# A change to a kernel

A Trainium2 kernel in raw Bass. Each change is traced through the code before it is run; then its result is given, and at the end why.

## The inputs

From the reference program:

~~~python
D_MODEL = 1024
BATCH = 1
SEQ = 512
DEPTH = 1
CHUNK = 64
N_PREV_CHUNKS = 8
BAND_CHUNKS = N_PREV_CHUNKS + 1
N_HEADS = 16
HEAD_DIM = 64
D_ATTN = N_HEADS * HEAD_DIM
D_CONV = D_MODEL
CONV_WIDTH = 3
MAX_REL = 256
D_FF = 4 * D_MODEL
N_BRANCHES = 2
EPS = 1e-6
NEG_INF = -1e30
DEPTH_2 = 2
F32 = jnp.float32
N_MIXERS = 4
GRID_W = 64
MEM_LEN = 256
NORM_EPS = 1e-6
ATT_HEADS = 16
ATT_KV_HEADS = 4
ATT_HEAD_DIM = D_MODEL // ATT_HEADS
ATT_Q_W = ATT_HEADS * ATT_HEAD_DIM
ATT_KV_W = ATT_KV_HEADS * ATT_HEAD_DIM
ROPE_THETA = 10000.0
WINDOW = 128
ATT_BLOCK = 128
NA_ROWS_MAX = 8
NA_COLS = 16
NA_QCOLS = 16
NA_KCOLS = NA_QCOLS + NA_COLS
X_HEADS = 4
X_HEAD_DIM = 128
X_W = X_HEADS * X_HEAD_DIM
HG_KEY_DIM = 128
HG_HEADS = D_MODEL // HG_KEY_DIM
HG_VAL_DIM = D_MODEL // HG_HEADS
HG_W = HG_HEADS * HG_KEY_DIM
HG_CHUNK = 16
SSM_INNER = 2 * D_MODEL
SSM_HEAD_DIM = 64
SSM_HEADS = SSM_INNER // SSM_HEAD_DIM
SSM_GROUPS = 8
SSM_HEADS_PER_GROUP = SSM_HEADS // SSM_GROUPS
def setup_inputs(seed=0):
    out = dict(first_inputs(seed))
    for name, value in second_inputs(seed + 1).items():
        if name != "x":
            out[name + "_2"] = value
    return out
def setup_inputs(seed=0):
    import zlib
    import numpy as np
    out = dict(_drawn_inputs(seed))
    spreads = {}
    factors = {'q_norm_g': 8.0,
     'k_norm_g': 8.0,
     'conv_b': 4.901,
     'b_gate': 8.0,
     'mem_norm_g_2': 4.602,
     'a_sink_2': 8.0,
     'b_lb_logits_2': 60.632,
     'ffn_conv_b_2': 4.283,
     'b_norm_g_2': 8.0}
    for name, (base, spread) in spreads.items():
        noise = np.random.default_rng([zlib.crc32(name.encode()), seed]).standard_normal(out[name].shape)
        drawn = base * np.exp(spread * noise) if base else spread * noise
        out[name] = jnp.asarray(drawn.astype(out[name].dtype))
    for name, factor in factors.items():
        out[name] = (out[name] * factor).astype(out[name].dtype)
    return out
~~~

## The kernel

This version passes the check below. Parts that the changes do not touch are left out, as marked.

~~~python
import itertools
from contextlib import ExitStack
import numpy as np
import concourse.bass as bass
from concourse import mybir
F32 = mybir.dt.float32
F32R = mybir.dt.float32r
ALU = mybir.AluOpType
ACT = mybir.ActivationFunctionType
P = 128
T = 512
D = 1024
DT = D // P
BLOCKS = T // P
# ... lines 15 to 19 left out
BANKS = 4
# ... lines 21 to 26 left out
MEM = 256
# ... lines 28 to 34 left out
PLACED = {"conv": [0, 1] * 12, "a_in": [1, 2, 3, 0, 6, 1, 2, 3, 0, 1, 2, 3, 0, 1, 0, 1],
          "memk0": [0, 1, 0, 1], "memv0": [0, 1], "memk1": [0, 1, 0, 1], "memv1": [0, 1], "last1": [4, 5, 6, 7]}
WIDE = {"up0": (6,), "ffn_in0": (4, 5, 6), "ffn_in1": (4, 5, 6), "a_out": (4,), "b_in": (6, 5), "b_out": (4,)}
# ... lines 38 to 74 left out
        self.slots = cbs * kt // SLOT_TILES
# ... lines 76 to 83 left out
def place_accumulators(stages, names):
    last, turn = {}, 0
    for name in names:
        st = stages[name]
        st.banks, st.before = [], []
        for c in range(MEM // P if name.startswith("memv") else st.cbs):
            extra = BANKS <= c < BANKS + len(WIDE.get(name, ()))
            if extra:
                bank = WIDE[name][c - BANKS]
            elif name in PLACED:
                bank = PLACED[name][c]
            else:
                bank = turn % BANKS
# ... lines 97 to 104 left out
    def wait(self):
        if self.last is not None:
            self.eng.wait_ge(*self.last)
    def __call__(self, ins, sem=None):
        sem = self.own if sem is None else sem
# ... lines 110 to 117 left out
        self.first, self.tiles, self.second = first, tiles, second
    def __getitem__(self, index):
        _, k, cols = index
        return self.first[:, k, cols] if k < self.tiles else self.second[:, k - self.tiles, cols]
class Unit:
    def __init__(self, q, k, width, bias, scale, sink, v, out_part, out_cols, last, dst, bank, blocks, at=0, heads_bias=None):
        self.q, self.k, self.width, self.bias, self.scale, self.sink = q, k, width, bias, scale, sink
        self.first = 3 * P - width if sink else 0
        self.v, self.out_part, self.out_cols, self.last, self.dst = v, out_part, out_cols, last, dst
        self.heads_bias, self.bank, self.at, self.blocks = heads_bias, bank, at, blocks
def build(nc, stream, x_in, mem_in, consts_in, rope_in, params_in, masks_in, ext_in, out):
    stages = {}
# ... lines 130 to 138 left out
    with ExitStack() as ctx:
        def sem(name):
            return ctx.enter_context(nc.semaphore(name))
        KB = 1024
# ... lines 143 to 148 left out
        x_res = sb("x_res", [DT, T], 48 * KB)
# ... lines 150 to 152 left out
        at = 96 * KB + -(-4 * CONST_W // 32) * 32
# ... lines 154 to 167 left out
        at = (at + 511) // 512 * 512
# ... lines 169 to 176 left out
        def ar(name, shape, kb, dtype=F32):
            return sb(name, shape, arena + int(kb * KB), dtype)
# ... lines 179 to 238 left out
        def const(name, n=P):
            c = CONST_COLS[name]
            return consts[:, c:c + n]
        def param(name, i=0):
            c = PARAM_COLS[name]
            return params[:, c + i:c + i + 1]
        acc = [ctx.enter_context(nc.psum_tensor(f"acc{i}", [P, T], F32)) for i in range(BANKS)]
        ps_s = [ctx.enter_context(nc.psum_tensor(f"ps_s{i}", [P, T], F32)) for i in range(2)]
        ps_t = ctx.enter_context(nc.psum_tensor("ps_t", [P, T], F32))
        ps_o = ctx.enter_context(nc.psum_tensor("ps_o", [P, T], F32))
# ... lines 249 to 261 left out
        split_made = sem("split_made")
# ... lines 263 to 265 left out
        place_accumulators(stages, [name for name, _, _ in STAGES if name not in TOKENS])
        banks = [*acc, *ps_s, ps_o, ps_t]
        SCORE_BANKS = [4, 5, 2, 3]
# ... lines 269 to 304 left out
        v_ready = sem("v_ready")
        rope_half = sem("rope_half")
        s_ready = sem("s_ready")
        s_used = sem("s_used")
        p_ready = sem("p_ready")
        pn_ready = sem("pn_ready")
        pt_made = sem("pt_made")
        pt_ready = sem("pt_ready")
# ... lines 313 to 318 stand in the diff
        last_pre = sem("last_pre")
        last_root = sem("last_root")
        last_rstd = sem("last_rstd")
        last_scaled = [sem(f"last_scaled{i}") for i in range(2)]
        last_turned = sem("last_turned")
        last_x = sem("last_x")
        eps_made = sem("eps_made")
# ... lines 326 to 353 left out
        for pair in range(HEADS // 2):
            for t, parity in itertools.product(range(BLOCKS), range(2)):
                h, off = 2 * pair + parity, HEAD_DIM * parity
                cols, last = slice(t * P, (t + 1) * P), parity == 1 and t == BLOCKS - 1
                units1.append(Unit(
# ... lines 359 to 362 left out
                    bank=SCORE_BANKS[2 * (t % 2) + parity], blocks=range(t + 1), heads_bias=(h, t == 0)))
# ... lines 364 to 366 left out
                units_win.append(Unit(
                    q=q_win[off:off + HEAD_DIM, pair, cols], k=k_win[off:off + HEAD_DIM, kv // 2, lo * P:hi * P],
                    width=(hi - lo) * P, bias=consts[:, m:m + (hi - lo) * P], scale=1.0, sink=(param("sink", h), small["neg_sink"][:, h:h + 1], h),
                    v=[v_win[:, b, kv * HEAD_DIM:(kv + 1) * HEAD_DIM] for b in range(lo, hi)],
                    out_part=off, out_cols=(t * P, (t + 1) * P), last=last, dst=o2[:, pair, :],
                    bank=SCORE_BANKS[2 * (t % 2) + parity], blocks=range(lo, hi)))
        for layer in range(2):
            for h in range(X_HEADS):
                for t in range(BLOCKS):
                    units_x[layer].append(Unit(
                        q=xq[:, h, t * P:(t + 1) * P], k=mem_k[layer][:, h, :], width=MEM, bias=small["zero"][:].to_broadcast([P, MEM]),
                        scale=float(P) ** -0.5, sink=None, v=[mem_v[layer][:, b, h * P:(h + 1) * P] for b in range(MEM // P)],
                        out_part=0, out_cols=(t * P, (t + 1) * P), last=t == BLOCKS - 1,
                        dst=o2[:, h + (0 if layer else DT), :], bank=SCORE_BANKS[t // 2], blocks=range(MEM // P), at=t % 2 * MEM))
# ... lines 381 to 394 left out
        after = lambda turn_: turn_ + (turn_ % TURN != TURN - 1)
# ... lines 396 to 401 left out
        TOKEN_BANKS = [0, 1, 2, 3, 4, 5, 6, 0, 1, 2, 3, 4, 5, 6, 0, 1, 2, 3, 4, 5, 7, 6, 0, 1]
        token_bank = [banks[i] for i in TOKEN_BANKS]
        def token_free(i):
            before = [j for j in range(i) if TOKEN_BANKS[j] == TOKEN_BANKS[i]]
            return (stages[TOKENS[before[-1] // BLOCKS]].free, before[-1] % BLOCKS + 1) if before else None
        def token_made(i):
            g, b = divmod(i, BLOCKS)
# ... lines 409 to 414 stand in the diff
        ACT_SLOTS = range(stages["b_in"].first_slot + 11, stages["b_out"].first_slot + 7)
        block = ctx.enter_context(nc.Block())
        @block.sync
        def _(sp):
            sp.dma_start(w_raw[:, 0, :], stream[0]).then_inc(loaded[0], 16)
            for i, part in enumerate(map(slice, X_CUTS[:-1], X_CUTS[1:])):
                sp.dma_start(x_res[:, part, :], x_in[:, part, :]).then_inc(x_loaded[i], 16)
            sp.dma_start(w_raw[:, 1, :], stream[1]).then_inc(loaded[1], 16)
            sp.dma_start(consts[:], consts_in).then_inc(small_in, 16)
            for s in range(2, RING):
                sp.dma_start(w_raw[:, s, :], stream[s]).then_inc(loaded[s], 16)
            sp.dma_start(masks_f32[:], masks_in).then_inc(masks_loaded, 16)
            with sp.Fori(1, n_slots // RING, 1) as it:
                for s in range(RING):
                    sp.wait_ge(slot_done, it * RING + (s + 1 - RING))
                    sp.dma_start(w_raw[:, s, :], stream[bass.ds(it * RING + s, 1)].rearrange("a p n -> p (a n)"))\
                        .then_inc(loaded[s], 16)
# ... lines 432 to 438 stand in the diff
        def _(pool):
            def split(slot):
                s = slot % RING
                pool.wait_ge(loaded[s], 16 * (slot // RING + 1))
                raw = w_raw[:, s, :]
                hi = w_hi[:, s, :, :].rearrange("p t n -> p (t n)")
                lo = w_lo[:, s, :, :].rearrange("p t n -> p (t n)")
                if slot in ACT_SLOTS:
                    hi_done, first = act_hi, 2 * (slot - ACT_SLOTS[0])
                else:
                    hi_done, first = hi_made, 2 * (slot - len(ACT_SLOTS) * (slot > ACT_SLOTS[0]))
                    for half in (slice(0, D // 2), slice(D // 2, D)):
                        nc.gpsimd.tensor_copy(hi[:, half], raw[:, half]).then_inc(hi_made, 1)
                parts = 2 if slot < 2 else 4
                for i in range(parts):
                    part = slice(i * D // parts, (i + 1) * D // parts)
# ... lines 455 to 461 left out
            for name, tiles in {"ffn_in0": 4 * DT, "b_in": 5 * DT, "ffn_in1": 6 * DT}.items():
                held[stages[name].first_slot + 4] = (h_ready, tiles + 2)
# ... lines 464 to 468 left out
        def _(pe):
# ... lines 470 to 480 left out
            def three_passes(st, ps, s, t, x_hi, x_lo, k, cols, done=1):
# ... lines 482 to 484 left out
                mm = nc.tensor.matmul(ps, lo, x_hi[:, k, 0:cols], start=False, stop=(k == st.kt - 1))
                if t == SLOT_TILES - 1 and done:
                    mm.then_inc(slot_done, done)
            def bank_free(st, c):
# ... lines 489 to 491 left out
                elif st.name == "conv":
                    pe.wait_ge(stages["v1"].free, c + 3)
                elif st.name == "gate":
                    pe.wait_ge(s_used, n["unit"])
                elif c == BANKS and st.name not in ("a_out", "b_out"):
                    pe.wait_ge(s_used, n["unit"])
                    out_free()
            def products(st, c, x_hi, x_lo, ready=None):
                bank_free(st, c)
                for k in range(st.kt):
# ... lines 502 to 506 left out
                    three_passes(st, banks[st.banks[c]][:], (st.first_slot + tile // SLOT_TILES) % RING,
                                 tile % SLOT_TILES, x_hi, x_lo, k, T)
            def lead_step(st, k, x_hi, x_lo, cols=T, done=1):
                for c in range(BANKS):
                    tile = k * BANKS + c
# ... lines 512 to 515 left out
                    three_passes(st, banks[st.banks[c]][:, 0:cols], (st.first_slot + tile // SLOT_TILES) % RING,
                                 tile % SLOT_TILES, x_hi, x_lo, k, cols, done)
            def lead_first(st, x_hi, x_lo, halves, ready):
# ... lines 519 to 521 left out
                for c in range(BANKS):
                    bank_free(st, c)
                    ps = banks[st.banks[c]][:]
# ... lines 525 to 527 left out
                for c in range(BANKS):
                    nc.tensor.matmul(banks[st.banks[c]][:], w_hi[:, s, c, :], x_lo[:, 0, :], start=False, stop=False)
# ... lines 530 to 559 left out
            def sum_square(i, tiles, ones, cols=T, sq=square):
# ... lines 561 to 564 left out
                nc.tensor.matmul(ps_t[:, 0:cols], ones, sq[:, n["sq"] % sq.shape[1], 0:cols],
                                 start=(i == 0), stop=(i == tiles - 1)).then_inc(sq_used, 1)
# ... lines 567 to 570 left out
            def summed_norm(cols=T):
# ... lines 572 to 575 left out
                nc.tensor.matmul(ps_t[:, 0:cols], const("ones"), rstd_in[:, 0:cols], start=True, stop=True).then_inc(x_summed, 1)
# ... lines 577 to 579 left out
            def transpose_v(st, c, src, blocks=BLOCKS):
# ... lines 581 to 583 left out
                for b in range(blocks):
                    mm = nc.tensor.transpose(ps_t[:, b * P:(b + 1) * P], src[:, b * P:(b + 1) * P], const("ident"))
                mm.then_inc(vt_done, 1)
            def scores(units, j):
# ... lines 588 to 593 left out
                for u in pair:
                    nc.tensor.matmul(banks[u.bank][:, u.at:u.at + u.width], u.q, u.k, start=True, stop=True).then_inc(s_ready, 1)
            def attention(units, p, p_t, also, begun=False):
                u0 = n["unit"]
                def turn_both(j):
                    take_t(pt_ready, u0 + 2 * j + 2)
                    pe.wait_ge(pn_ready, u0 + 2 * j + 2)
                    for i in range(2):
                        src = p[:, (u0 + 2 * j + i) % P_BUFS, units[2 * j].first:]
                        for b in range(2):
                            cols = slice((2 * i + b) * P, (2 * i + b + 1) * P)
                            mm = nc.tensor.transpose(ps_t[:, cols], src[:, b * P:(b + 1) * P], const("ident"))
                    mm.then_inc(pt_made, 2)
                def turn(i):
# ... lines 608 to 611 left out
                    for b in range(u.width // P):
                        mm = nc.tensor.transpose(ps_t[:, b * P:(b + 1) * P], src[:, b * P:(b + 1) * P], const("ident"))
                    mm.then_inc(pt_made, 1)
                def weigh(turn_):
# ... lines 616 to 625 left out
                    for at, (lane, b, i) in enumerate(order):
# ... lines 627 to 629 left out
                        mm = nc.tensor.matmul(
# ... lines 631 to 633 left out
                        if at >= len(order) - lanes:
                            mm.then_inc(pv_done, len(g))
# ... lines 636 to 658 left out
            def tokens(g, x_hi, x_lo, ready, then):
                st = stages[TOKENS[g]]
                for s in range(st.slots):
                    slot = st.first_slot + s
                    pe.wait_ge(split_made, slot + 1)
                    for b in range(BLOCKS):
# ... lines 665 to 669 left out
                        for half in range(2):
# ... lines 671 to 673 left out
                            hi, lo = (w[:, slot % RING, BANKS * half:BANKS * (half + 1), :].rearrange("p t n -> p (t n)")
# ... lines 675 to 678 left out
                            mm = nc.tensor.matmul(out_, x_hi[:, k, cols], lo, start=False, stop=(k == st.kt - 1))
                        if b == BLOCKS - 1:
                            mm.then_inc(slot_done, 1)
                        elif s == st.slots - 1:
                            mm.then_inc(tok_made, 1)
                        then(s * BLOCKS + b)
            def first_sums(at):
# ... lines 686 to 688 left out
                if at == 10:
                    take_t(rms_tok_made, 1)
                    pe.wait_ge(rms_ready, 1)
                    for b in range(BLOCKS):
                        mm = nc.tensor.transpose(ps_t[:, b * P:(b + 1) * P], rms[:, b * P:(b + 1) * P], const("ident"))
                    mm.then_inc(rms_turned, 1)
            def turn_tokens(g, at):
                if at in (2, 4, 6, 8):
# ... lines 697 to 700 left out
                    for c in range(BANKS):
                        cols = slice(c * P, (c + 1) * P)
                        mm = nc.tensor.transpose(ps_t[:, cols], qk_tok[:, i % 2, cols], const("ident"))
                    mm.then_inc(qk_turned, 1)
# ... lines 705 to 729 left out
            def square_sums(src, last):
                for b in range(BLOCKS):
                    mm = nc.tensor.matmul(ps_t[:, b:b + 1], src[:, b * P:(b + 1) * P], const("ones")[:, 0:1],
                                          start=False, stop=last and b == BLOCKS - 1)
                return mm
            def turning(st, count):
                bank_free(st, 0)
                for _ in range(count):
                    nc.tensor.matmul(banks[st.banks[0]][:, 0:P], const("ones"), const("ident"), start=True, stop=True)
            def last_block(st, x_hi, x_lo, sq, then):
                tiles = st.cbs * st.kt
                block_tiles(st, tiles - st.kt, tiles - 3, x_hi, x_lo)
# ... lines 742 to 745 left out
                nc.tensor.matmul(ps_t[:, 0:BLOCKS], const("ones"), small["zero"][:].to_broadcast([P, BLOCKS]), start=True, stop=False)
                square_sums(rstd_in, False)
                block_tiles(st, tiles - 3, tiles, x_hi, x_lo)
# ... lines 749 to 754 left out
                for b in range(BLOCKS):
                    mm = nc.tensor.matmul(ps_o[:, b * P:(b + 1) * P], rstd[:, b:b + 1].to_broadcast([P, P]), const("ident"),
                                          start=True, stop=True)
                mm.then_inc(y_rstd, 1)
                turning(then, 9)
                n["o"] += 1
            def last_slot(st, s, blocks):
                slot = st.first_slot + s
                pe.wait_ge(split_made, slot + 1)
                for b in blocks:
                    cols = slice(b * P, (b + 1) * P)
                    if s == 0 and st.name == "last0":
                        bank_free(st, b)
                    for half in range(2):
                        k = 2 * s + half
                        if b == 0 and st.name == "last0":
                            pe.wait_ge(hid_ready, FF2 + k + 1)
                        hi, lo = (w[:, slot % RING, BANKS * half:BANKS * (half + 1), :].rearrange("p t n -> p (t n)") for w in (w_hi, w_lo))
                        out_ = banks[st.banks[b]][:]
                        nc.tensor.matmul(out_, hid_hi[:, k, cols], hi, start=(k == 0), stop=False)
                        nc.tensor.matmul(out_, hid_lo[:, k, cols], hi, start=False, stop=False)
                        mm = nc.tensor.matmul(out_, hid_hi[:, k, cols], lo, start=False, stop=(k == st.kt - 1))
                    if s == st.slots - 1 and (b < BLOCKS - 1 or st.name == "last1"):
                        mm.then_inc(last_made, 1)
                    elif b == BLOCKS - 1 and not (st.name == "last1" and s >= st.slots - LAST_SLOTS):
                        mm.then_inc(slot_done, 1)
            def last_turn(b):
                for half in range(2):
                    bank = banks[stages["last0"].banks[2 * (b % 2) + half]]
# ... lines 784 to 790 stand in the diff
                    mm.then_inc(last_turned, 1)
            def last_blocks():
# ... lines 793 to 805 stand in the diff
                lead(st, h_hi, h_lo, waits_for(h_ready, n["h"]), halves=4 + 2 * layer)
                block_at(st, BANKS, h_hi, h_lo)
                block_tiles(st, (BANKS + 1) * DT, (BANKS + 1) * DT + DT // 2, h_hi, h_lo)
                summed_norm()
                block_tiles(st, (BANKS + 1) * DT + DT // 2, (BANKS + 2) * DT, h_hi, h_lo)
                for c in range(BANKS + 2, st.cbs):
                    block_at(st, c, h_hi, h_lo)
                n["h"] += DT
# ... lines 814 to 823 left out
            def mixer_out(st, x_hi, then, first=BANKS):
# ... lines 825 to 828 left out
            def both_norms(k):
                early_norm(k)
                if k == 6:
# ... lines 832 to 835 left out
                    nc.tensor.matmul(ps_t[:, 0:MEM], const("ones"), mem_sq[:, 0, 0:MEM], start=True, stop=True)
                    for b in range(MEM // P):
                        mm = nc.tensor.matmul(ps_t[:, MEM + b:MEM + b + 1], mem_sq[:, 0, b * P:(b + 1) * P], const("ones")[:, 0:1],
                                              start=True, stop=True)
                    mm.then_inc(x_summed, 1)
            lead(st, h_hi, h_lo, waits_for(h_ready, n["h"]), both_norms)
            n["h"] += DT
            for c in range(BANKS, XQ_FIRST):
# ... lines 844 to 848 left out
            def mem_values(st, first, end):
                for i in range(first, end):
# ... lines 851 to 856 left out
                    hi, lo = (w[:, slot % RING, BANKS * (k % 2):BANKS * (k % 2 + 1), :].rearrange("p t n -> p (t n)") for w in (w_hi, w_lo))
                    out_, cols = banks[st.banks[b]][:], slice(b * P, (b + 1) * P)
                    nc.tensor.matmul(out_, mem_hi[:, k, cols], hi, start=(k == 0), stop=False)
                    nc.tensor.matmul(out_, mem_lo[:, k, cols], hi, start=False, stop=False)
                    mm = nc.tensor.matmul(out_, mem_hi[:, k, cols], lo, start=False, stop=(k == st.kt - 1))
                    if k % 2 and b == MEM // P - 1:
                        mm.then_inc(slot_done, 1)
            also = {i: [] for i in range(-2, len(units_win) + len(units_x[0]))}
            def side_step(name, i):
                if name == "a_in":
                    block_tiles(st, i, i + 1, h_hi, h_lo)
                elif name.startswith("memv"):
# ... lines 869 to 876 left out
            def mem_ready():
                pe.wait_ge(stages["a_in"].free, stages["a_in"].cbs)
                for name in ("memk0", "memv0"):
                    pe.wait_ge(stages[name].free, len(stages[name].banks))
# ... lines 881 to 893 left out
            lead_tiles = BANKS * st.kt
# ... lines 895 to 898 left out
            mixer_out(st, o_hi2, stages["ffn_in0"], BANKS + 1)
# ... lines 900 to 929 left out
            def head_scores(h, part):
                qd, grow = (hg_qd_f, hg_qd_b), (hg_grow_f, hg_grow_b)
                def own(d, bank):
                    for b in range(BLOCKS):
                        cols = slice(b * P, (b + 1) * P)
                        mm = nc.tensor.matmul(bank[:, cols], grow[d][:, cols], qd[d][:, cols], start=True, stop=True)
                    mm.then_inc(hg_st, 1)
                def level(i, bank):
                    for b in range(BLOCKS):
# ... lines 939 to 943 left out
                        mm = nc.tensor.matmul(bank[:, cols], hg_level_k[:, i, cols], q_, start=True, stop=True)
                    mm.then_inc(hg_st, 1)
# ... lines 946 to 962 left out
            def head_keys(h, d):
                take_t(hg_ke, 2 * h + d + 1)
                for b in range(BLOCKS):
                    mm = nc.tensor.transpose(ps_t[:, b * P:(b + 1) * P], hg_block_k[d][:, b * P:(b + 1) * P], const("ident"))
                mm.then_inc(hg_ket, 1)
            def head_updates(h, d):
                bank = ps_s[1 - d]
# ... lines 970 to 972 left out
                for b in range(BLOCKS - 1):
                    src = b + d
                    mm = nc.tensor.matmul(bank[:, b * P:(b + 1) * P], [hg_ke_f, hg_ke_b][d][:, src, :], hg_v[:, src, :],
                                          start=True, stop=True)
                mm.then_inc(hg_u, 1)
            def head_sum(h):
                take_t(hg_log, h + 1)
                pe.wait_ge(sq_ready, n["sq"] + 1)
                nc.tensor.matmul(ps_t[:], const("ones"), ffn_tmp[:, 0, :], start=True, stop=True).then_inc(sq_used, 1)
                n["sq"] += 1
            def head_out(h):
                pe.wait_ge(hg_chain, h + 1)
                out_free()
                for b in range(BLOCKS):
# ... lines 987 to 992 left out
                    for i, (left, right) in enumerate(parts):
                        mm = nc.tensor.matmul(ps_o[:, cols], left, right, start=(i == 0), stop=(i == len(parts) - 1))
                mm.then_inc(hg_o, 1)
# ... lines 996 to 1035 left out
        def _(act):
# ... lines 1037 to 1065 left out
            def x_half(i, gain, dst=None):
                nc.scalar.activation(h_hi[:, i, :] if dst is None else dst, x_res[:, i, :], ACT.Copy, scale=gain(i)).then_inc(x_hi_made, 1)
            def x_square(i, dst=None):
# ... lines 1069 to 1072 left out
                nc.scalar.activation(dst, x_res[:, i, :], ACT.Square).then_inc(x_sq, 1)
# ... lines 1074 to 1076 left out
            def attention(units, p, p_t, also, between=None):
# ... lines 1078 to 1092 left out
                def take(i):
# ... lines 1094 to 1097 left out
                    nc.scalar.activation(p_t[:, b, turned(i):turned(i) + u.width], ps_t[:, 0:u.width], ACT.Copy).then_inc(pt_ready, 1)
                def take_both(j):
# ... lines 1100 to 1103 left out
                    nc.scalar.activation(p_t[:, b:b + 2, turned(2 * j):turned(2 * j) + T // 2], ps_t[:].rearrange("p (u n) -> p u n", u=2), ACT.Copy).then_inc(pt_ready, 2)
# ... lines 1105 to 1117 left out
                def out_of(j):
                    if units[2 * j + 1].last:
                        act.wait_ge(pv_done, u0 + 2 * j + 2)
                        nc.scalar.activation(units[2 * j + 1].dst, ps_o[:], ACT.Copy).then_inc(o_copied, 1)
# ... lines 1122 to 1138 left out
            for part, (first, end) in enumerate(zip(X_CUTS[:-1], X_CUTS[1:])):
# ... lines 1140 to 1142 left out
                for i in range(first, end):
                    nc.scalar.activation(h_hi[:, i, :], x_res[:, i, :], ACT.Copy, scale=param("norm1_g", i)).then_inc(x_hi_made, 1)
# ... lines 1145 to 1159 left out
            def take_tokens(i):
                g, b = divmod(i, BLOCKS)
                act.wait_ge(qk_turned, i + 1)
                nc.scalar.activation(qk[:, BANKS * g:BANKS * (g + 1), b * P:(b + 1) * P], ps_t[:].rearrange("p (c n) -> p c n", n=P),
                                     ACT.Copy, scale=param("q_g") if g < 2 else small["k_g8"][:]).then_inc(qk_ready, 1)
# ... lines 1165 to 1195 left out
            for i in range(2 * HALF):
# ... lines 1197 to 1202 left out
                nc.scalar.activation(u_hi[:, i % HALF, :], t_, ACT.Copy).then_inc(u_hi_made, 1)
# ... lines 1204 to 1206 left out
            def gelus(layer):
                for i in range(FF2):
# ... lines 1209 to 1212 left out
                    nc.scalar.activation(hid_hi[:, i, :], t_, ACT.Copy).then_inc(hid_hi_made, 1)
# ... lines 1214 to 1247 left out
            def mem_halves(tiles):
                for i in tiles:
                    nc.scalar.activation(mem_hi[:, i, :], mem[:, i, :], ACT.Copy, scale=param("mem_g", i)).then_inc(x_hi_made, 1)
            def take_memory(layer):
                st_ = stages[f"memv{layer}"]
                act.wait_ge(slot_done, st_.first_slot + st_.slots)
# ... lines 1254 to 1296 left out
            def head_keys(h, d):
# ... lines 1298 to 1300 left out
                nc.scalar.activation([hg_ke_f, hg_ke_b][d][:].rearrange("p b n -> p (b n)"), ps_t[:], ACT.Copy).then_inc(hg_ke, 1)
# ... lines 1302 to 1317 left out
            def round_slot(h, at):
                slot = ACT_SLOTS[0] + 5 * h + at
                if slot in ACT_SLOTS:
# ... lines 1321 to 1323 left out
                    for half in (slice(0, D // 2), slice(D // 2, D)):
                        nc.scalar.activation(hi[:, half], w_raw[:, s, half], ACT.Copy).then_inc(act_hi, 1)
            def heads_hi(first, end):
                act.wait_ge(slot_done, st.first_slot + st.slots)
                for i in range(first, end):
                    act.wait_ge(hg_normed, i + 1)
                    nc.scalar.activation(o_hi3[:, X_HEADS + i, 0:T], o2[:, X_HEADS + i, :], ACT.Copy).then_inc(o_hi_made, 1)
# ... lines 1331 to 1334 left out
            for h in range(HG_HEADS):
# ... lines 1336 to 1351 left out
                elif h == HG_HEADS - 1:
# ... lines 1353 to 1356 left out
                nc.scalar.activation(hg_v[:].rearrange("p b n -> p (b n)"), ps_t[:], ACT.Copy).then_inc(v_ready, 1)
# ... lines 1358 to 1371 left out
            head_square(HG_HEADS - 1)
            head_root()
            post_norm(stages["b_out"])
            next_input(lambda i: param("norm_g", 48 + i))
            gelus(1)
            def last_square(half, b):
                bank = banks[stages[f"last{half}"].banks[b]][:]
# ... lines 1379 to 1391 stand in the diff
                act.wait_ge(last_made, BLOCKS + b)
                last_square(1, b)
                act.wait_ge(last_sum, BLOCKS + b + 1)
# ... lines 1395 to 1400 stand in the diff
        @block.vector
        def _(dve):
            step = Order(dve, dve_own)
            n = {"y": 0, "rms": 0, "v": 0, "unit": 0, "o": 0, "x": 0, "x_hi": DT}
            def split(src, hi, lo, sem_, gain=None):
                step.wait()
                if gain is None:
# ... lines 1408 to 1419 left out
            def layer_input(src, gain, cols=T, tiles=range(DT)):
                for i in tiles:
                    split(src[:, i, 0:cols], h_hi[:, i, 0:cols], h_lo[:, i, 0:cols], h_ready, gain(i))
            def x_rest(i, gain, dst=None, part=None):
# ... lines 1424 to 1426 left out
                step(nc.vector.scalar_tensor_tensor(h_lo[:, i, :] if dst is None else dst, x_res[:, i, :], gain(i),
                                                    f32(h_hi[:, i, :] if part is None else part), ALU.mult, ALU.subtract), h_ready)
            def x_sum(i):
# ... lines 1430 to 1435 left out
                else:
                    step(nc.vector.tensor_tensor(rstd_in[:], rstd_in[:], square[:, i % 2, :], ALU.add), done)
            def x_sums():
                for i in range(1, DT):
                    dve.wait_ge(x_sq, n["x"] + i + 1)
                    step.wait()
                    step(nc.vector.tensor_tensor(ps_t[:] if i < DT - 1 else rstd_in[:], ps_t[:], x_squares[:, i, :], ALU.add),
                         x_total if i == DT - 1 else None)
                n["x"] += DT
            def add_norm(gain, next_gain=None, summed=True):
# ... lines 1446 to 1451 left out
                def scaled_y(i):
                    step.wait()
                    step(nc.vector.scalar_tensor_tensor(ps_s[i % 2][:], y_all[:, i, :], gain(i), ps_o[:], ALU.mult, ALU.mult),
# ... lines 1455 to 1459 left out
                for i, after in zip(range(DT), [*range(1, DT), None]):
                    step.wait()
                    step(nc.vector.tensor_tensor(x_res[:, i, :], ps_s[i % 2][:], x_res[:, i, :], ALU.add), x_ready)
# ... lines 1463 to 1467 left out
            def take(st, c, dst):
                dve.wait_ge(slot_done, st.made(c))
                step.wait()
                step(nc.vector.tensor_copy(dst, banks[st.banks[c]][:]), st.free)
            def take_y(st, sq):
                for i in range(DT):
                    if i < DT - 1:
                        take(st, i, y_all[:, i, :])
                    if i >= 2:
                        dve.wait_ge(y_sq, DT * n["y"] + i)
                        step.wait()
                        step(nc.vector.tensor_tensor(ps_t[:] if i < DT - 1 else rstd_in[:], ps_t[:], sq[:, (i - 1) % 2, :], ALU.add), y_sq_used)
                dve.wait_ge(y_sq, DT * (n["y"] + 1))
                take(st, DT - 1, y_all[:, DT - 1, :])
            def scaled(st, c, dst, factor=None, rstd_of=rstd_in):
# ... lines 1483 to 1485 left out
                src, by = banks[st.banks[c]][:, 0:cols], rstd_of[:, 0:cols]
# ... lines 1487 to 1500 left out
            def attention(units, p, also):
                u0 = n["unit"]
                def top(i):
                    u, b = units[i], (u0 + i) % P_BUFS
                    dve.wait_ge(s_ready, u0 + i + 1 if units[i ^ 1].bank != u.bank else u0 + (i | 1) + 1)
# ... lines 1506 to 1641 left out
            def conv(c):
# ... lines 1643 to 1646 left out
                if part == 1:
# ... lines 1648 to 1650 left out
                    step(nc.vector.tensor_scalar(t_, u, w[2], param("conv_b", i), ALU.mult, ALU.add))
                    step.wait()
                    step(nc.vector.scalar_tensor_tensor(t_[:, 1:T], u[:, 0:T - 1], w[1], t_[:, 1:T], ALU.mult, ALU.add))
                    step.wait()
                    step(nc.vector.scalar_tensor_tensor(t_[:, 2:T], u[:, 0:T - 2], w[0], t_[:, 2:T], ALU.mult, ALU.add))
                elif part == 2:
# ... lines 1657 to 1672 left out
            for i in range(DT):
                for b in range(2):
# ... lines 1675 to 1677 left out
                    step(nc.vector.scalar_tensor_tensor(g, g, 1.0, banks[st.banks[2 * i + b]][:], ALU.add, ALU.mult), st.free)
                step.wait()
                step(nc.vector.tensor_tensor(gates[:, i, :], gates[:, i, :], gates[:, DT + i, :], ALU.add))
                split(gates[:, i, :], h_hi[:, i, :], h_lo[:, i, :], m_ready)
            st, gain = stages["out"], lambda i: param("norm2_g", i)
            for i in range(DT):
                dve.wait_ge(slot_done, st.made(i))
                step.wait()
                step(nc.vector.scalar_tensor_tensor(x_res[:, i, :], banks[st.banks[i]][:], 0.5, x_res[:, i, :], ALU.mult, ALU.add),
# ... lines 1687 to 1700 left out
            for half in range(2):
                st = stages[f"up{half}"]
                for i in range(HALF):
                    dve.wait_ge(slot_done, st.made(i))
                    step.wait()
                    step(nc.vector.scalar_tensor_tensor(u_tmp[:, i % 2, :], banks[st.banks[i]][:], 0.0, rstd_in[:], ALU.max, ALU.mult), st.free)
# ... lines 1707 to 1710 left out
                for i in range(DT):
                    dve.wait_ge(slot_done, st.made(i))
                    step.wait()
                    step(nc.vector.tensor_tensor(x_res[:, i, :], banks[st.banks[i]][:], x_res[:, i, :], ALU.add), st.free)
                    if half == 1:
                        x_rest(i, lambda i: param("norm_g", i))
                        x_sum(i)
            def conv_mlp(layer, next_gain, summed=True):
                invert_rms(rstd_in)
                st = stages[f"ffn_in{layer}"]
                def conv(i):
                    g, t_ = hid_tmp[:, i, :], ffn_tmp[:, i % 2, :]
                    w = [param("ffn_w", (3 * layer + k) * FF2 + i) for k in range(3)]
                    scaled(st, 2 * i, g)
                    step.wait()
                    step(nc.vector.tensor_scalar(t_, g, w[1], param("ffn_b", layer * FF2 + i), ALU.mult, ALU.add))
                    step.wait()
                    step(nc.vector.scalar_tensor_tensor(t_[:, 1:T], g[:, 0:T - 1], w[0], t_[:, 1:T], ALU.mult, ALU.add))
                    step.wait()
                    step(nc.vector.scalar_tensor_tensor(t_[:, 0:T - 1], g[:, 1:T], w[2], t_[:, 0:T - 1], ALU.mult, ALU.add),
# ... lines 1731 to 1742 left out
                    conv(i)
                    if i:
                        hidden_rest(i - 1)
                    hidden(i)
                hidden_rest(FF2 - 1)
                if layer == 0:
                    take_y(stages["ffn_out0"], ffn_tmp)
# ... lines 1750 to 1764 stand in the diff
                    dve.wait_ge(last_root, b + 1)
                    step.wait()
                    step(nc.vector.reciprocal(last_inv[:, b:b + 1], last_rms[:, b:b + 1]), last_rstd)
# ... lines 1768 to 1777 stand in the diff
                add_norm(lambda i: param("norm_g", 32 * layer + 8 + i), lambda i: param("norm_g", 32 * layer + 16 + i))
            def split_out(i, o_hi, taken=None):
                if taken is not None:
                    dve.wait_ge(o_copied, taken)
                split(o2[:, i, :], o_hi[:, i, 0:T], o_lo2[:, i, :], o_ready)
            for i in range(1, DT // 2):
                dve.wait_ge(x_sq, n["x"] + 2 * i + 2)
                step.wait()
                step(nc.vector.tensor_tensor(mem_sq[:, 0, :], mem_sq[:, 0, :], mem_sq[:, i, :], ALU.add))
            step.wait()
            step(nc.vector.tensor_tensor(mem_sq[:, 0, 0:MEM], mem_sq[:, 0, 0:MEM], mem_sq[:, 0, MEM:], ALU.add), x_total)
# ... lines 1789 to 1796 left out
            for c in range(XQ_FIRST):
                if c < 10:
                    dst, turned = q_win[:, c, :] if c < DT else k_win[:, c - DT, :], ps_s[c % 2][:]
                    dve.wait_ge(rope_half, 4 * (c + 1))
                    step.wait()
                    step(nc.vector.scalar_tensor_tensor(dst, banks[st.banks[c]][:], float(HEAD_DIM) ** -0.5 if c < DT else 1.0,
# ... lines 1803 to 1806 left out
                    step(nc.vector.tensor_tensor(dst, dst, turned, ALU.add), rope_ready)
                elif c < 12:
# ... lines 1809 to 1813 left out
            def mem_rest(i):
# ... lines 1815 to 1817 left out
                step(nc.vector.scalar_tensor_tensor(mem_lo[:, i, :], mem[:, i, :], param("mem_g", i), f32(mem_hi[:, i, :]),
# ... lines 1819 to 1825 left out
            for layer in range(2):
                for c in range(BANKS):
# ... lines 1828 to 1835 left out
            conv_mlp(0, lambda i: param("norm_g", 32 + i))
# ... lines 1837 to 1856 left out
            def head_states(h):
                for d, state in enumerate([hg_state_f, hg_state_b]):
                    dve.wait_ge(hg_u, 2 * h + d + 1)
                    blk = small_of("block", d)
                    u_ = ps_s[1 - d][:, 0:(BLOCKS - 1) * P].rearrange("p (b n) -> p b n", n=P)
                    for i in range(BLOCKS - 1):
# ... lines 1863 to 1866 left out
                        else:
                            over = b + d
                            step(nc.vector.scalar_tensor_tensor(state[:, b, :], state[:, b + 2 * d - 1, :], blk[:, over:over + 1],
                                                                u_[:, b, :], ALU.mult, ALU.add))
                step.wait()
                step(nc.vector.tensor_tensor(hg_ke_f[:], hg_s_f[:], hg_s_b[:], ALU.add), hg_chain)
# ... lines 1873 to 2030 left out
    half = HEAD_DIM // 2
# ... lines 2032 to 2051 left out
def layout(a):
# ... lines 2053 to 2060 left out
    cols = np.concatenate([np.arange(h * HEAD_DIM, (h + 1) * HEAD_DIM) for h in perm])
# ... lines 2062 to 2073 left out
    tiles = np.concatenate([np.asarray(o).reshape(-1, P, P) for o in order])
    at = 0
# ... lines 2076 to 2102 left out
~~~

## The check

Each version is built for the chip and then run in the instruction-level simulator with its race detector on. The run must end, and the outputs must be finite and agree with the reference within bounds. A version can fail by a data race, a semaphore race, a deadlock, NaN or inf, wrong values, a read of memory that it has not written, or a refusal by the build. The simulator fills memory that was never written with NaN and refuses most reads of bytes that still belong to an earlier tile. The race detector takes semaphore waits and drains, with what follows from them, as order. Queue order serves between TensorE's matmuls and transposes, except in the row-tile case below; on another engine it does not order a compute instruction's write after an earlier compute instruction's read, whatever the distance. It also counts as data races, when nothing orders them, two engines on one PSUM bank and 32-partition quadrant, reads included; two matmuls from different row tiles of one tiling mode into one bank and quadrant; and two Pool instructions in which different Q7 cores both read or both write the same 16 partitions, the cores being counted from each operand's start partition. A wait on an engine's compute instruction covers its earlier compute instructions. Most reads of SBUF or PSUM bytes last written under another tensor's name are refused, padding included.

## Change 1, to the kernel above

~~~diff
--- before.py
+++ after.py
@@ -313,6 +313,8 @@
         pv_done = sem("pv_done")
         o_taken = sem("o_taken")
         o_copied = sem("o_copied")
+        gain_turned = sem("gain_turned")
+        gain_made = sem("gain_made")
         last_made = sem("last_made")
         last_taken = sem("last_taken")
         last_sum = sem("last_sum")
@@ -409,6 +411,7 @@
             st = stages[TOKENS[g]]
             return (tok_made, (BLOCKS - 1) * g + b + 1) if b < BLOCKS - 1 else (slot_done, st.first_slot + st.slots)
         LAST_SLOTS = 4
+        gain_row = ar("gain_row", [2, T], 88)
         last_y = y_all[:, 0:BLOCKS, :]
         last_o = y_all[:, BLOCKS:2 * BLOCKS, :].rearrange("p (b h) n -> p b h n", b=2)
         last_sums, last_rms, last_inv = small["head_sums"], small["head_root"], small["head_inv"]
@@ -432,7 +435,7 @@
             for b in range(BLOCKS):
                 for first in (0, DT // 2):
                     cols, tiles = slice(b * P, (b + 1) * P), slice(first, first + DT // 2)
-                    sp.wait_ge(last_x, DT * b + first + DT // 2)
+                    sp.wait_ge(last_x, 2 * b + first // (DT // 2) + 1)
                     sp.dma_start(out[:, tiles, cols], x_res[:, tiles, cols]).then_inc(stored, 16)
             sp.wait_ge(stored, 16 * 2 * BLOCKS)
         @block.gpsimd
@@ -784,7 +787,7 @@
                     if b == 0:
                         pe.wait_ge(last_taken, BLOCKS)
                     elif b >= 2:
-                        pe.wait_ge(last_x, DT * (b - 2) + (half + 1) * DT // 2)
+                        pe.wait_ge(last_x, 2 * (b - 2) + half + 1)
                     pe.wait_ge(last_scaled[half], b + 1)
                     for i in range(DT // 2):
                         mm = nc.tensor.transpose(bank[:, i * P:(i + 1) * P], last_o[:, b % 2, half, i * P:(i + 1) * P], const("ident"))
@@ -793,13 +796,18 @@
                 first, st = stages["last0"], stages["last1"]
                 for s in range(first.slots):
                     last_slot(first, s, range(BLOCKS))
+                    if s in (1, 2):
+                        for i in range(BANKS):
+                            mm = nc.tensor.transpose(ps_s[s - 1][:, i * P:(i + 1) * P],
+                                                     param("norm_g", 56 + BANKS * (s - 1) + i).to_broadcast([P, P]), const("ident"))
+                        mm.then_inc(gain_turned, 1)
                 for s in range(st.slots - LAST_SLOTS):
                     last_slot(st, s, range(BLOCKS))
                 for b in range(BLOCKS):
                     for s in range(st.slots - LAST_SLOTS, st.slots):
+                        if b and s == st.slots - 1:
+                            last_turn(b - 1)
                         last_slot(st, s, [b])
-                    if b:
-                        last_turn(b - 1)
                 last_turn(BLOCKS - 1)
             def conv_mlp(layer):
                 st = stages[f"ffn_in{layer}"]
@@ -1379,13 +1387,15 @@
                 if BLOCKS * half + b >= 2:
                     act.wait_ge(last_sum, BLOCKS * half + b - 1)
                 nc.scalar.activation(ffn_tmp[:, b % 2, :], bank, ACT.Square, accum_out=last_sums[:, BLOCKS * half + b:BLOCKS * half + b + 1]).then_inc(last_sum, 1)
+            for half in range(2):
+                act.wait_ge(gain_turned, half + 1)
+                nc.scalar.activation(gain_row[:, half, :], ps_s[half][:], ACT.Copy).then_inc(gain_made, 1)
             for b in range(BLOCKS):
                 if b < BLOCKS - 1:
                     act.wait_ge(last_made, b + 1)
                 else:
                     act.wait_ge(slot_done, stages["last0"].first_slot + stages["last0"].slots)
                 last_square(0, b)
-                nc.scalar.activation(last_y[:, b, :], banks[stages["last0"].banks[b]][:], ACT.Copy).then_inc(last_taken, 1)
             nc.scalar.activation(small["root_warm"][:], small["eps_d"][:], ACT.Sqrt)
             act.wait_ge(last_pre, 1)
             for b in range(BLOCKS):
@@ -1395,6 +1405,8 @@
                 nc.scalar.activation(last_rms[:, b:b + 1], last_sums[:, BLOCKS + b:BLOCKS + b + 1], ACT.Sqrt, scale=1.0 / D,
                                      bias=last_rms[:, BLOCKS + b:BLOCKS + b + 1]).then_inc(last_root, 1)
                 act.wait_ge(last_rstd, b + 1)
+                if b == 0:
+                    act.wait_ge(last_taken, BLOCKS)
                 if b >= 2:
                     act.wait_ge(last_turned, 2 * (b - 2) + 1)
                 nc.scalar.activation(last_o[:, b % 2, 0, :], last_y[:, b, :], ACT.Copy, scale=last_inv[:, b:b + 1]).then_inc(last_scaled[0], 1)
@@ -1750,15 +1762,18 @@
                     add_norm(lambda i: param("norm_g", 24 + i), next_gain, summed)
             def last_add(b):
                 cols = slice(b * P, (b + 1) * P)
-                for i in range(DT):
-                    if i % (DT // 2) == 0:
-                        dve.wait_ge(last_turned, 2 * b + i // (DT // 2) + 1)
-                    bank, at = banks[stages["last0"].banks[2 * (b % 2) + i // (DT // 2)]], i % (DT // 2) * P
-                    step.wait()
-                    step(nc.vector.scalar_tensor_tensor(x_res[:, i, cols], bank[:, at:at + P], param("norm_g", 56 + i), x_res[:, i, cols],
-                                                        ALU.mult, ALU.add), last_x)
+                for half in range(2):
+                    tiles = slice(half * BANKS, (half + 1) * BANKS)
+                    dve.wait_ge(last_turned, 2 * b + half + 1)
+                    step.wait()
+                    step(nc.vector.tensor_tensor(x_res[:, tiles, cols], banks[stages["last0"].banks[2 * (b % 2) + half]][:].rearrange("p (i n) -> p i n", n=P),
+                                                 x_res[:, tiles, cols], ALU.add), last_x)
             def last_blocks():
-                dve.wait_ge(last_sum, BLOCKS)
+                dve.wait_ge(gain_made, 2)
+                for b in range(BLOCKS):
+                    dve.wait_ge(last_sum, b + 1)
+                    step.wait()
+                    step(nc.vector.tensor_tensor(last_y[:, b, :], banks[stages["last0"].banks[b]][:], gain_row[:, 0, :], ALU.mult), last_taken)
                 step.wait()
                 step(nc.vector.tensor_scalar(last_rms[:, BLOCKS:2 * BLOCKS], last_sums[:, 0:BLOCKS], 1.0 / D, EPS, ALU.mult, ALU.add), last_pre)
                 for b in range(BLOCKS):
@@ -1768,10 +1783,10 @@
                     if b >= 2:
                         dve.wait_ge(last_turned, 2 * (b - 2) + 2)
                     step.wait()
-                    step(nc.vector.tensor_scalar(last_o[:, b % 2, 1, :], banks[stages["last1"].banks[b]][:], last_inv[:, b:b + 1], None, ALU.mult),
-                         last_scaled[1])
-                    if b:
-                        last_add(b - 1)
+                    step(nc.vector.scalar_tensor_tensor(last_o[:, b % 2, 1, :], banks[stages["last1"].banks[b]][:], last_inv[:, b:b + 1],
+                                                        gain_row[:, 1, :], ALU.mult, ALU.mult), last_scaled[1])
+                    if b < BLOCKS - 1:
+                        last_add(b)
                 last_add(BLOCKS - 1)
             def mixer_out(layer):
                 take_y(stages["ab"[layer] + "_out"], square)
~~~

### Trace

1. Hunks in order.
 - Two semaphores, `gain_turned` and `gain_made`, are added.
 - `gain_row` [2, 512] fp32 is placed at arena + 88 KB, 4096 bytes per partition.
 - The sync stores wait for `last_x` in units of 2 per block instead of 8.
 - The PE `last_turn` wait on `last_x` is rescaled the same way.
 - During `last0`, slots s = 1 and 2, PE transposes broadcast `norm_g` columns into `ps_s[0]` and `ps_s[1]`. `last_turn(b - 1)` moves before the final slot of block b.
 - ACT copies `ps_s[half]` to `gain_row` and increments `gain_made`. Its copy to `last_y` is removed, and a `last_taken` wait is added at b = 0.
 - DVE now writes `last_y` as bank times `gain_row[:, 0, :]`, and `last_o[.., 1, :]` with `gain_row[:, 1, :]`. `last_add` becomes two [P, 4, P] adds, and its call moves from b - 1 to b.

2. `last_x` counts. `last_add(b)` increments once per half, so the total after block b is 2b + 2. The sync wait is `2 * b + first // (DT // 2) + 1`: for b = 0 it is 1 and 2, for b = 3 it is 7 and 8. The final total is 8, so every store wait is met. Half 0 covers tiles 0 to 3 and half 1 covers tiles 4 to 7, which matches the stored slices.

3. Can the new order deadlock?
 - At b = 0, DVE makes the reciprocal and `last_scaled[1]` = 1, then waits in `last_add(0)` for `last_turned` 1 and 2.
 - PE runs `last_turn(0)` in block 1 before the last slot. It needs `last_taken` 4 and both `last_scaled` at 1. ACT gives `last_scaled[0]` after `last_rstd` 1, so nothing of block 1 is needed.
 - At b = 2, `last_turn(1)` needs both `last_scaled` at 2. Block 1 is complete by then.
 - `last_turn(2)` waits for `last_x` 1 and 2, given by `last_add(0)`. `last_turn(3)` waits for 3 and 4, given by `last_add(1)`.
 - DVE at b = 3 waits for `last_turned` 4, then calls `last_add(3)` once after the loop. No cycle appears.

4. `last_made` counts. `last0` gives 3 (b < 3) and its block 3 gives `slot_done`. `last1` gives 4 more. ACT's wait at `BLOCKS + b` is 4 for b = 0, which is the first `last1` block. This is unchanged and holds.

5. `last_y` and the `last0` banks. DVE reads bank b after `last_sum` b + 1, so ACT's square of that bank is finished. PE overwrites `last0` banks in `last_turn(0)` after `last_taken` 4, which now comes from DVE's four reads. ACT reads `last_y` only after `act.wait_ge(last_taken, BLOCKS)` at b == 0, and later blocks follow on the same queue. These orders close.

6. Orientation and operands. The transpose of a column broadcast over 128 columns gives out[m, n] = param[n], a row of gains repeated on all partitions. Tile i lands at columns 128i, matching the `last_y` layout of token rows by features. Multiplying the gain before the per-token scale and the turn is algebraically equal. Each DVE instruction has at most one PSUM tensor input: `last_add` has one bank and `x_res`, and the scaled product has one bank and `gain_row`. The Trainium skill's PSUM page allows one.

7. What did `ps_s` hold before s = 1? `ffn_in1` uses banks 4 and 5 for cbs 4 and 5, which belong to pair i = 2. At s = 1, PE has waited for `hid_ready` at FF2 + 4, after DVE's `hidden_rest(3)`, so those reads are finished. This side closes from the printed lines, apart from any use of `ps_s` in the omitted ones.

8. Who writes `ps_s` next? `PLACED` has `"last1": [4, 5, 6, 7]`, and `banks = [*acc, *ps_s, ps_o, ps_t]`, so bank 4 is `ps_s[0]` and bank 5 is `ps_s[1]`. `last1` block 0 thus writes `ps_s[0]` with `start=(k == 0)` at its slot 0, and block 1 writes `ps_s[1]`. The reader in between is ACT: `nc.scalar.activation(gain_row[:, half, :], ps_s[half][:], ACT.Copy)`. Does PE wait for this read?

9. The waits in `last_slot`, printed whole, are as follows. `split_made` is for the slot. `bank_free(st, b)` is taken only if `s == 0 and st.name == "last0"`. `hid_ready` is taken only for `last0` and b == 0. For `last1` only `split_made` remains. `last_blocks` between the transposes and the `last1` slots adds no wait either. `gain_made` is waited for only by DVE in `last_blocks`; being new, it cannot occur in omitted unchanged lines.

10. Is there an indirect edge?
 - The gain copies stand after `gelus(1)` in ACT's program. The last `hid_ready` that PE takes depends on ACT's earlier gelu output, which precedes the copies and does not cover them.
 - Every later product of the copies is waited for on PE only through `last_turn`, which first runs in block 1 of the last four `last1` slots. By then slot 0 has already rewritten `ps_s[0]` and `ps_s[1]`.
 - `split_made` follows Pool work that depends on `loaded`, and the reload on `slot_done`, which PE itself raises. The printed lines give no path from ACT's copy. Some of Pool's lines are omitted, but they predate the copies, and a wait there on a final-stage semaphore has no support.

11. The write by TensorE to `ps_s[0]` and the read by ScalarE of the same bank and quadrants are therefore unordered. In time the copy would likely finish several microseconds earlier, since PE still runs the rest of `last0`. The detector takes waits as order and not elapsed time. The Trainium skill's PSUM page also requires PSUM to be guarded by semaphore per bank and quadrant. Before the change no ACT read of `ps_s` stood at this place.

12. `gain_row` bytes. ACT writes both halves and DVE reads them after `gain_made` 2, under the same name. Which older tensor occupies arena + 88 KB is left out, so nothing is concluded.

13. Ranking. The counts, the deadlock test, the values and the operands close. The missing PE wait between ACT's read of `ps_s[0]`/`ps_s[1]` and the first `last1` matmuls is present on every schedule. The expected first failure is a data race on PSUM banks 4 and 5.

Verdict before the run: it fails with a data race (chance of passing: 7 in 100).

### Result

The version failed with a data race.

~~~text
PsumBankConflict: PSUM bank conflict (core 0): PE WRITE(ps_s0) and the earlier Activation READ(ps_s0) both use PSUM bank 4, partitions 0-31, and nothing orders them: the earlier instruction is Activation instruction #1018 and engine PE is only synchronized with Activation instructions through #1017.
Prior Instruction I-18547 : ACT Activation wait:S[gain_turned]>=1 out=[dt.float32@gain_row_156_set:[[1024, 128], [1, 512]]] in=[dt.float32@ps_s0_set:[[512, 128], [1, 512]], 0, 1, 0] func=ActivationFunctionType.Copy  update:S[gain_made]++1
Current Instruction I-16120 :  PE Matmult wait:S[split_made]>=374 out=[dt.float32@ps_s0_set:[[512, 128], [1, 512]]] in=[dt.float32r@w_hi_51_set+1024:[[6144, 128], [1, 512]], dt.float32r@hid_hi_128_set:[[11264, 128], [1, 128]]] start_tensor_calc=True stop_tensor_calc=False tile_size=(128, 128) tile_position=(0, 0) 
~~~

## Trying a fix

Steps 8 to 11 found it: the reader is ACT's `gain_row` copy from `ps_s0`, #1018 (PE knows #1017), and the writer is `last1`'s first matmul in bank 4, waiting only for `split_made` 374. PE needs a wait for both copies before `last1`; one covers bank 5 too.

~~~diff
--- before.py
+++ after.py
@@ -802,4 +802,5 @@
                                                      param("norm_g", 56 + BANKS * (s - 1) + i).to_broadcast([P, P]), const("ident"))
                         mm.then_inc(gain_turned, 1)
+                pe.wait_ge(gain_made, 2)
                 for s in range(st.slots - LAST_SLOTS):
                     last_slot(st, s, range(BLOCKS))
~~~

`gain_made` 2 follows both ACT reads, so every `last1` write to `ps_s` comes after them. The copies need only `gelus(1)` and `gain_turned`, which PE raises in `last0` slots 1 and 2, so no cycle arises. ACT raises `gain_made` exactly twice. The remaining risk is a later fault in the moved turns, the DVE products or the `gain_row` bytes that this race hid; the traced counts and bank orders close. Chance of passing: 87 in 100.

The patched version passed the check.

The pass confirms that one `pe.wait_ge(gain_made, 2)` before `last1` orders both copies ahead of its first matmuls in their banks; the patched version was not run on a chip. It cures the fault and keeps the whole change. It gives up a little overlap: block 0 at slot 0 writes only `ps_s[0]`, yet now also waits for the copy out of `ps_s[1]`. Waiting for `gain_made` 1 before block 0 and for 2 before block 1 of that slot should order the same pairs and keep this overlap.

## Why change 1 failed

The deciding rule is the check's: two engines on one PSUM bank and quadrant need an order, reads included. The Trainium skill's PSUM page gives the chip's side: no arbitration, and an overlap raises `PSUM_COLLISION` with wrong data. Before the change, the printed lines had no ACT read of `ps_s` here; the gain was a `param` operand of DVE's `last_add`. ACT's copies come only after `gelus(1)`, so PE may by then be near the end of `last0`; how often the two would overlap on a chip was not measured.

The trace in hindsight. The verdict before the run was right. Step 8 decided it by matching `PLACED` with `banks`, and step 9 by listing the waits in `last_slot`; the message confirms the pair and its direction.

Step 10 rested on left-out Pool and gelu lines, and its view that Pool adds no edge was a guess; the message confirms that no path reaches the first copy. Step 7 leaned on left-out increments of `hid_ready`. Step 11's "several microseconds" is an unmeasured estimate.

The patched version keeps the new counts, call order and `gain_row`. Its pass settles, for the simulator, the deadlock test of step 3, the values of step 6, the earlier use of `ps_s` in step 7 and the placement left open in step 12.

To carry over. When a change parks a temporary in a PSUM bank between two stages, look up which bank the next stage's first matmuls take, and find a chain of waits, direct or through other engines, that leads from the temporary's reader to those matmuls; a wait in the consumer of the copied data protects the bank only if PE in turn waits on that consumer before them.
